# A change to a kernel

A Trainium2 kernel in Tile. Each change is traced through the code before it is run; then its result is given, and at the end why.

## The inputs

From the reference program:

~~~python
D_MODEL = 2048
BATCH = 1
SEQ = 256
DEPTH = 1
MIX_WIDTH = D_MODEL // 2
N_BRANCHES = 3
EPS = 1e-6
CHUNK = 128
GM_WIDTH = MIX_WIDTH
GM_GROUP_CH = 128
GM_GROUPS = GM_WIDTH // GM_GROUP_CH
S5_WIDTH = MIX_WIDTH
S5_GROUP_CH = 16
S5_GROUPS = S5_WIDTH // S5_GROUP_CH
S5_STATE = 64
DT_MIN = 1e-3
DT_MAX = 1e-1
SB_WIDTH = MIX_WIDTH
SB_HEAD_DIM = 128
SB_HEADS = SB_WIDTH // SB_HEAD_DIM
SB_BLOCK = 128
PROJ_COLS = 2 * GM_WIDTH + S5_WIDTH + 3 * SB_WIDTH + N_BRANCHES * D_MODEL
D_FF = 4 * D_MODEL
kernel_name = "hybrid_gated_gmlp_s5_stickbreak"
~~~

The reference program's inputs, by name, type and shape:

~~~text
x: float32 [1, 256, 2048]
norm1_g: float32 [1, 2048]
w_in: float32 [1, 2048, 12288]
b_gate: float32 [1, 3, 2048]
gm_norm_g: float32 [1, 1024]
gm_w_s: float32 [1, 8, 128, 128]
gm_b_s: float32 [1, 8, 128]
s5_lambda_re: float32 [1, 64, 64]
s5_lambda_im: float32 [1, 64, 64]
s5_log_dt: float32 [1, 64]
s5_b_re: float32 [1, 64, 64, 16]
s5_b_im: float32 [1, 64, 64, 16]
s5_c_re: float32 [1, 64, 16, 64]
s5_c_im: float32 [1, 64, 16, 64]
s5_d: float32 [1, 1024]
s5_w_glu: float32 [1, 1024, 1024]
s5_b_glu: float32 [1, 1024]
w_branch: float32 [1, 3, 1024, 2048]
w_out: float32 [1, 2048, 2048]
norm2_g: float32 [1, 2048]
w_mlp_in: float32 [1, 2048, 8192]
w_mlp_out: float32 [1, 8192, 2048]
final_g: float32 [2048]
~~~

## The kernel

This version passes the check below.

~~~python
import math
from contextlib import ExitStack
import numpy as np
import concourse.bass as bass
import concourse.tile as tile
from concourse import mybir
from concourse._compat import with_exitstack
F32 = mybir.dt.float32
F32R = mybir.dt.float32r
I32 = mybir.dt.int32
AF = mybir.ActivationFunctionType
ALU = mybir.AluOpType
AX = mybir.AxisListType
P = 128
D = 2048
T = 256
NT = T // P
KT = D // P
MIX = 1024
MT = MIX // P
FF = 8192
NPAIR = 32
EPS = 1e-6
NACT = 32
NWARM = 6
NWARM2 = 3
NRAW = 4
MANUAL = [getattr(mybir.EngineType, n) for n in ("PE", "DVE", "Activation", "SP")]
UNIT_NS = 2560.0
NCRED = 2
MAGIC = 12582912.0
C_G1, C_G2, C_BG, C_GM, C_D, C_GLU = 0, 16, 32, 80, 88, 96
NCOLS = 104
class Split:
    def __init__(self, ctx, nkt, name):
        self.ctx, self.name = ctx, name
        self.t = [None] * (nkt // 2)
    def pair(self, i):
        if self.t[i] is None:
            self.t[i] = self.ctx.a4([P, 2, 2, T], F32R, f"{self.name}{i}")
        return self.t[i]
    def hi(self, kt):
        return self.pair(kt // 2)[:, kt % 2, 0, :]
    def lo(self, kt):
        return self.pair(kt // 2)[:, kt % 2, 1, :]
class Ctx:
    pass
class Metered:
    def __init__(self, eng):
        self.eng, self.spent = eng, 0.0
    def __getattr__(self, name):
        fn = getattr(self.eng, name)
        def call(*a, **kw):
            o = kw.get("out", a[0] if a else None)
            n = 1
            for d in o.shape[1:]:
                n *= d
            if name == "tensor_reduce":
                n = 16
            fast = name in ("tensor_scalar", "memset", "tensor_copy")
            self.spent += (180 if n <= 128 else 65) + n * (0.52 if fast else 1.042)
            return fn(*a, **kw)
        return call
@with_exitstack
def hybrid_trunk(
    ctx: ExitStack,
    tc: tile.TileContext,
    x: bass.AP,
    w_in: bass.AP,
    w_br: bass.AP,
    w_out: bass.AP,
    w_glu: bass.AP,
    w_m1: bass.AP,
    w_m2: bass.AP,
    cols: bass.AP,
    final_g: bass.AP,
    gm_ws: bass.AP,
    gm_bs: bass.AP,
    s5_par: bass.AP,
    s5_b: bass.AP,
    s5_c: bass.AP,
    out: bass.AP,
):
    nc = tc.nc
    V, S, G, PE = Metered(nc.vector), nc.scalar, nc.gpsimd, nc.tensor
    ctx.enter_context(tc.manual_schedule(engines=set(MANUAL)))
    const = ctx.enter_context(tc.tile_pool(name="const", bufs=1))
    acts = ctx.enter_context(tc.tile_pool(name="acts", bufs=NACT))
    wraw = ctx.enter_context(tc.tile_pool(name="wraw", bufs=NRAW))
    whi = ctx.enter_context(tc.tile_pool(name="whi", bufs=4))
    wlo = ctx.enter_context(tc.tile_pool(name="wlo", bufs=4))
    s5w = ctx.enter_context(tc.tile_pool(name="s5w", bufs=2))
    dram = ctx.enter_context(tc.tile_pool(name="dram", bufs=1, space=bass.MemoryType.DRAM))
    ps_mm = ctx.enter_context(tc.tile_pool(name="ps_mm", bufs=4, space=bass.MemoryType.PSUM))
    ps_sd = ctx.enter_context(tc.tile_pool(name="ps_sd", bufs=4, space=bass.MemoryType.PSUM))
    env = Ctx()
    def a4(shape, dt, name):
        return acts.tile(shape, dt, tag="a4", name=name)
    env.a4 = a4
    def cst(shape, name, dt=F32):
        return const.tile(shape, dt, tag=name, name=name)
    def t2k(shape, name):
        return s5w.tile(shape, F32, tag="t2k", name=name)
    def side(name):
        return ps_sd.tile([P, 512], F32, tag="sd", name=name)
    units = []
    def add_units(src, g, k0, k1):
        r = []
        for ku in range(k0, k1):
            r.append(len(units))
            units.append(src[g, ku])
        return r
    plan = []
    for kind, i, g in (("s5", 0, 4), ("s5", 1, 5), ("q", 0, 6), ("k", 0, 8), ("v", 0, 10),
                       ("q", 1, 7), ("k", 1, 9), ("v", 1, 11),
                       ("vg", 0, 2), ("vg", 1, 3), ("u", 0, 0), ("u", 1, 1)):
        plan.append((kind, i, add_units(w_in, g, 0, 8)))
    for d in range(4):
        for n in (2, 0):
            plan.append((f"gate{n}", d, add_units(w_in, 12 + 4 * n + d, 0, 8)))
            plan.append((f"br{n}", d, add_units(w_br[n], d, 0, 4)))
    for d in range(4):
        plan.append(("gate1", d, add_units(w_in, 12 + 4 + d, 0, 8)))
    for i in range(2):
        plan.append(("glu", i, add_units(w_glu, i, 0, 4)))
    for d in range(4):
        plan.append(("br1", d, add_units(w_br[1], d, 0, 4)))
    for i in range(4):
        plan.append(("out", i, add_units(w_out, i, 0, 8)))
    for q in range(4):
        for i in range(4):
            plan.append(("m1", (q, i), add_units(w_m1, 4 * q + i, 0, 8)))
        for i in range(4):
            plan.append(("m2", (q, i), add_units(w_m2, i, 8 * q, 8 * q + 8)))
    raws, loaded = [], {}
    def dma_to(n, parts=1):
        while len(raws) <= min(n, len(units) - 1):
            u = len(raws)
            raw = wraw.tile([P, 2, 512], F32, tag="raw", name=f"raw{u}")
            w = 2 // parts
            for k in range(0, 2, w):
                nc.sync.dma_start(raw[:, k:k + w, :], units[u][:, k:k + w, :])
            raws.append(raw)
    nconv = [0]
    def conv_to(n, parts=1):
        while nconv[0] <= min(n, len(units) - 1):
            u = nconv[0]
            dma_to(u)
            raw = raws[u]
            raws[u] = None
            if u >= len(units) - 4:
                hi, lo = (a4([P, 2, 512], F32R, f"{n_}{u}") for n_ in ("hi", "lo"))
            else:
                hi = whi.tile([P, 2, 512], F32R, tag="hi", name=f"hi{u}")
                lo = wlo.tile([P, 2, 512], F32R, tag="lo", name=f"lo{u}")
            w = 2 // parts
            for j in range(parts):
                k = slice(j * w, j * w + w)
                S.copy(hi[:, k, :], raw[:, k, :])
                V.tensor_sub(lo[:, k, :], raw[:, k, :], hi[:, k, :].bitcast(F32))
            loaded[u] = (hi, lo)
            nconv[0] += 1
    BAR = "bar"
    tasks = []
    credit = [0.0]
    def pump():
        credit[0] = min(credit[0] + UNIT_NS - V.spent, NCRED * UNIT_NS)
        V.spent = 0.0
        for ent in list(tasks):
            while credit[0] > V.spent:
                try:
                    c = next(ent[1])
                except StopIteration:
                    tasks.remove(ent)
                    break
                if c == BAR:
                    break
    def drain(name):
        for ent in list(tasks):
            if ent[0] == name:
                for _ in ent[1]:
                    pass
                tasks.remove(ent)
    def spawn(name, gen, front=True):
        tasks.insert(0 if front else len(tasks), (name, gen))
    slot = [0]
    late = []
    def flush():
        due = [f for n, f in late if n <= slot[0]]
        late[:] = [e for e in late if e[0] > slot[0]]
        for f in due:
            f()
    def later(n, f):
        late.append((slot[0] + n, f))
    def begin_unit(u, lead):
        dma_to(u + 5)
        conv_to(u + lead)
        flush()
        return loaded.pop(u)
    def end_unit():
        pump()
        slot[0] += 1
    def run_T(us, src, evac, lead=3, mid=None, delay=1):
        ps = [ps_mm.tile([P, 2, T], F32, tag="mm", name=f"mm{us[0]}_{b}") for b in range(2)]
        nk = len(us)
        for i, u in enumerate(us):
            hi, lo = begin_unit(u, lead)
            for nb in range(4):
                po = ps[nb // 2][:, nb % 2, :]
                for k in range(2):
                    kt = 2 * i + k
                    wh = hi[:, k, nb * P:(nb + 1) * P]
                    PE.matmul(po, lhsT=wh, rhs=src.hi(kt), start=kt == 0 and nb % 2 == 0, stop=False)
                    PE.matmul(po, lhsT=wh, rhs=src.lo(kt), start=False, stop=False)
                if nb == 1 and mid is not None:
                    mid(i)
            for nb in range(4):
                po = ps[nb // 2][:, nb % 2, :]
                for k in range(2):
                    kt = 2 * i + k
                    PE.matmul(po, lhsT=lo[:, k, nb * P:(nb + 1) * P], rhs=src.hi(kt), start=False,
                              stop=kt == 2 * nk - 1 and nb % 2 == 1)
            if i == nk - 1:
                for b in range(2):
                    late.append((slot[0] + delay, lambda b=b: evac(b, ps[b])))
                flush()
            end_unit()
    def run_N(us, src, evac):
        ps = [ps_mm.tile([P, 512], F32, tag="mm", name=f"mm{us[0]}_{tt}") for tt in range(NT)]
        nk = len(us)
        for i, u in enumerate(us):
            hi, lo = begin_unit(u, 3)
            for part in range(2):
                for tt in range(NT):
                    for k in range(2):
                        kt = 2 * i + k
                        xh = src.hi(kt)[:, tt * P:(tt + 1) * P]
                        xl = src.lo(kt)[:, tt * P:(tt + 1) * P]
                        if part == 0:
                            PE.matmul(ps[tt], lhsT=xh, rhs=hi[:, k, :], start=kt == 0, stop=False)
                            PE.matmul(ps[tt], lhsT=xl, rhs=hi[:, k, :], start=False, stop=False)
                        else:
                            PE.matmul(ps[tt], lhsT=xh, rhs=lo[:, k, :], start=False,
                                      stop=kt == 2 * nk - 1)
            if i == nk - 1:
                for tt in range(NT):
                    late.append((slot[0] + 1, lambda tt=tt: evac(tt, ps[tt])))
            end_unit()
    def run_last(us, src, evac):
        w = []
        nk = len(us)
        for tt, c0, c1 in ((0, 0, 512), (1, 0, 256), (1, 256, 512)):
            ps = ps_mm.tile([P, 512], F32, tag="mm", name=f"mml{tt}_{c0}")
            po = ps[:, 0:c1 - c0]
            for kt in range(2 * nk):
                if kt % 2 == 0 and tt == 0:
                    w.append(begin_unit(us[kt // 2], 7))
                    slot[0] += 1
                hi, lo = (t[:, kt % 2, c0:c1] for t in w[kt // 2])
                xh = src.hi(kt)[:, tt * P:(tt + 1) * P]
                xl = src.lo(kt)[:, tt * P:(tt + 1) * P]
                PE.matmul(po, lhsT=xh, rhs=hi, start=kt == 0, stop=False)
                PE.matmul(po, lhsT=xh, rhs=lo, start=False, stop=False)
                PE.matmul(po, lhsT=xl, rhs=hi, start=False, stop=kt == 2 * nk - 1)
            evac(tt, c0, c1, po)
    def inv_rms(ss, n, name):
        w = ss.shape[1]
        s = cst([P, w], name + "_s")
        V.tensor_reduce(out=s, in_=ss, axis=AX.X, op=ALU.add)
        V.tensor_scalar(out=s, in0=s, scalar1=1.0 / n, scalar2=EPS, op0=ALU.mult, op1=ALU.add)
        r = cst([P, w], name + "_r")
        G.tensor_tensor(r, s, mhalf[:, 0:w], ALU.pow)
        return r
    def sumsq(src, acc, junk):
        S.activation(junk, src, AF.Square, accum_out=acc)
    def split1(dst, kt, src):
        S.copy(dst.hi(kt), src)
        V.tensor_sub(dst.lo(kt), src, dst.hi(kt).bitcast(F32))
    def split2(dst, i, src):
        t = dst.pair(i)
        S.copy(t[:, :, 0, :], src)
        V.tensor_sub(t[:, :, 1, :], src, t[:, :, 0, :].bitcast(F32))
    def transposes(chunk, half, name):
        pts = []
        for j in range(2):
            pt = side(f"{name}_{j}")
            for tt in range(NT):
                PE.transpose(pt[:, tt * P:(tt + 1) * P],
                             chunk[:, tt, (2 * half + j) * P:(2 * half + j + 1) * P], ident)
            pts.append(pt)
        return pts
    def split_scaled(pts, dst, kt0, gcol):
        for j, pt in enumerate(pts):
            kt = kt0 + j
            sc = colv[:, gcol + kt:gcol + kt + 1]
            S.activation(dst.hi(kt), pt[:, :T], AF.Copy, scale=sc)
            V.scalar_tensor_tensor(out=dst.lo(kt), in0=pt[:, :T], scalar=sc,
                                   in1=dst.hi(kt).bitcast(F32), op0=ALU.mult, op1=ALU.subtract)
    xt = [a4([P, NT, 512], F32, f"x{c}") for c in range(4)]
    def load_x(c, lo=0, hi=512):
        nc.sync.dma_start(xt[c][:, :, lo:hi],
                          x[:, c * 512 + lo:c * 512 + hi].rearrange("(a p) c -> p a c", p=P))
    load_x(0, 0, 256)
    dma_to(0, parts=2)
    load_x(0, 256, 512)
    dma_to(1)
    load_x(1)
    dma_to(2)
    load_x(2)
    dma_to(3)
    load_x(3)
    mhalf = cst([P, NT], "mhalf")
    V.memset(mhalf, -0.5)
    S.copy(cst([P, NT], "warm"), mhalf)
    colv = cst([P, NCOLS], "colv")
    S.dma_start(colv, cols)
    par = cst([P, 3, NPAIR], "par")
    S.dma_start(par, s5_par)
    ones = cst([P, P], "ones")
    G.memset(ones, 1.0)
    ident = cst([P, P], "ident")
    G.affine_select(out=ident, in_=ones, pattern=[[1, P]], compare_op=ALU.is_equal,
                    fill=0.0, base=0, channel_multiplier=-1)
    nones = cst([P, P], "nones")
    G.memset(nones, -1.0)
    ntri = cst([P, P], "ntri")
    G.affine_select(out=ntri, in_=nones, pattern=[[-1, P]], compare_op=ALU.is_gt,
                    fill=0.0, base=0, channel_multiplier=1)
    pw = side("pwarm")
    wz = cst([P, P], "wz")
    V.memset(wz, 0.0)
    def warm(n):
        for i in range(n):
            PE.matmul(pw[:, 0:P], lhsT=wz, rhs=wz, start=True, stop=True)
    warm(NWARM)
    xs = Split(env, KT, "xs")
    ss1 = cst([P, NT, 4], "ss1")
    ssv = cst([P, NT, 2], "ssv")
    ss2 = cst([P, NT, 4], "ss2")
    ss3 = cst([P, NT, 5], "ss3")
    V.memset(ss3, 0.0)
    rbc = cst([P, T], "rbc")
    r1 = []
    def x_half(i):
        c, half = divmod(i, 2)
        pt = transposes(xt[c], half, f"xt{i}")
        if i == 0:
            warm(NWARM2)
        split_scaled(pt, xs, 2 * i, C_G1)
    def norm1_sums():
        for c in range(4):
            for tt in range(NT):
                sumsq(xt[c][:, tt, :], ss1[:, tt, c:c + 1], xt[c][:, tt, :])
            yield BAR
        yield from norm1_rows()
    def norm1_rows():
        r1.append(inv_rms(ss1, D, "r1"))
        yield BAR
        diag = [t2k([P, P], f"diag{tt}") for tt in range(NT)]
        for tt in range(NT):
            V.tensor_scalar(out=diag[tt], in0=ident, scalar1=r1[0][:, tt:tt + 1], scalar2=None, op0=ALU.mult)
        yield BAR
        pr = side("prow")
        for tt in range(NT):
            PE.matmul(pr[:, tt * P:(tt + 1) * P], lhsT=ones, rhs=diag[tt], start=True, stop=True)
        yield BAR
        S.copy(rbc, pr[:, :T])
    s5x = [a4([P, 4, T], F32, f"s5x{i}") for i in range(2)]
    gs = Split(env, MT, "gs")
    ud = dram.tile([P, MT, 2, T], F32R, name="ud")
    bd = dram.tile([P, MT, 2, 2 * P], F32R, name="bd")
    st = {}
    def s5_split_b():
        for i in range(2):
            br = a4([P, 4, 2 * P], F32, f"br{i}")
            S.dma_start(br, s5_b[:, 4 * i:4 * i + 4])
            yield BAR
            yield BAR
            hi = a4([P, 4, 2 * P], F32R, f"bh{i}")
            lo = a4([P, 4, 2 * P], F32R, f"bl{i}")
            S.copy(hi, br)
            V.tensor_sub(lo, br, hi.bitcast(F32))
            yield 1135
            yield BAR
            G.dma_start(bd[:, 4 * i:4 * i + 4, 0, :], hi)
            G.dma_start(bd[:, 4 * i:4 * i + 4, 1, :], lo)
    def s5_split_u(i):
        hi = a4([P, 4, T], F32R, f"uh{i}")
        lo = a4([P, 4, T], F32R, f"ul{i}")
        S.copy(hi, s5x[i])
        V.tensor_sub(lo, s5x[i], hi.bitcast(F32))
        yield 1135
        yield BAR
        G.dma_start(ud[:, 4 * i:4 * i + 4, 0, :], hi)
        G.dma_start(ud[:, 4 * i:4 * i + 4, 1, :], lo)
    def dve_exp(dst, src, name):
        sh = list(src.shape)
        def tmp(n, dt=F32):
            return s5w.tile(sh, dt, tag="e" + n, name=f"{name}_{n}", bufs=1)
        xc, n, r, p, n1 = tmp("x"), tmp("n"), tmp("r"), tmp("p"), tmp("m")
        V.tensor_scalar(out=xc, in0=src, scalar1=-104.0, scalar2=89.0, op0=ALU.max, op1=ALU.min)
        V.tensor_scalar(out=n, in0=xc, scalar1=1.4426950408889634, scalar2=MAGIC, op0=ALU.mult, op1=ALU.add)
        V.tensor_scalar(out=n, in0=n, scalar1=-MAGIC, scalar2=None, op0=ALU.add)
        V.scalar_tensor_tensor(out=r, in0=n, scalar=-0.693359375, in1=xc, op0=ALU.mult, op1=ALU.add)
        V.scalar_tensor_tensor(out=r, in0=n, scalar=2.12194440e-4, in1=r, op0=ALU.mult, op1=ALU.add)
        yield 500
        V.tensor_scalar(out=p, in0=r, scalar1=1.0 / 5040, scalar2=None, op0=ALU.mult)
        for f in (720, 120, 24, 6, 2, 1):
            V.scalar_tensor_tensor(out=p, in0=p, scalar=1.0 / f, in1=r, op0=ALU.add, op1=ALU.mult)
        V.tensor_scalar(out=p, in0=p, scalar1=1.0, scalar2=None, op0=ALU.add)
        yield 800
        V.tensor_scalar(out=n1, in0=n, scalar1=0.5, scalar2=MAGIC, op0=ALU.mult, op1=ALU.add)
        V.tensor_scalar(out=n1, in0=n1, scalar1=-MAGIC, scalar2=None, op0=ALU.add)
        V.tensor_sub(n, n, n1)
        for i, m in enumerate((n1, n)):
            e = tmp(f"i{i}", I32)
            V.tensor_scalar(out=e, in0=m, scalar1=8388608.0, scalar2=127.0 * 8388608.0,
                            op0=ALU.mult, op1=ALU.add)
            V.tensor_mul(p if i == 0 else dst, p, e.bitcast(F32))
        yield 700
    def s5_prep():
        lre, lim, ldt = par[:, 0, :], par[:, 1, :], par[:, 2, :]
        sh = [P, NPAIR]
        def tl(n):
            return cst(sh, "s5_" + n)
        dt, mag, a, b = tl("dt"), tl("mag"), tl("a"), tl("b")
        yield from dve_exp(dt, ldt, "edt")
        V.tensor_mul(a, lre, dt)
        yield from dve_exp(mag, a, "emag")
        V.tensor_mul(a, lim, dt)
        V.tensor_scalar(out=b, in0=a, scalar1=0.15915494309189535, scalar2=MAGIC, op0=ALU.mult, op1=ALU.add)
        V.tensor_scalar(out=b, in0=b, scalar1=-MAGIC, scalar2=None, op0=ALU.add)
        for c in (-6.28125, -0.0019350051879882812, -3.019916050561733e-07):
            V.scalar_tensor_tensor(out=a, in0=b, scalar=c, in1=a, op0=ALU.mult, op1=ALU.add)
        V.tensor_scalar(out=a, in0=a, scalar1=-3.1415925, scalar2=3.1415925, op0=ALU.max, op1=ALU.min)
        cs = cst([P, 2, NPAIR], "s5_cs")
        sh_ = tl("shalf")
        yield 700
        yield BAR
        S.activation(cs[:, 1, :], a, AF.Sin)
        S.activation(sh_, a, AF.Sin, scale=0.5)
        yield BAR
        V.tensor_mul(sh_, sh_, sh_)
        V.tensor_scalar(out=cs[:, 0, :], in0=sh_, scalar1=-2.0, scalar2=1.0, op0=ALU.mult, op1=ALU.add)
        nre, nim, den = tl("nre"), tl("nim"), tl("den")
        V.tensor_mul(nre, mag, cs[:, 0, :])
        V.tensor_scalar(out=nre, in0=nre, scalar1=-1.0, scalar2=None, op0=ALU.add)
        V.tensor_mul(nim, mag, cs[:, 1, :])
        V.tensor_mul(den, lre, lre)
        V.tensor_mul(a, lim, lim)
        V.tensor_add(den, den, a)
        V.reciprocal(den, den)
        yield 1000
        kre, kim = tl("kre"), tl("kim")
        V.tensor_mul(kre, nre, lre)
        V.tensor_mul(a, nim, lim)
        V.tensor_add(kre, kre, a)
        V.tensor_mul(kre, kre, den)
        V.tensor_mul(kim, nim, lre)
        V.tensor_mul(a, nre, lim)
        V.tensor_sub(kim, kim, a)
        V.tensor_mul(kim, kim, den)
        yield 800
        e1 = a4([P, 2, NPAIR, 16], F32, "e1")
        e16 = a4([P, 2, NPAIR, 8], F32, "e16")
        t1 = s5w.tile([P, 2, NPAIR, 8], F32, tag="T1", name="et1", bufs=1)
        t2 = s5w.tile([P, 2, NPAIR, 8], F32, tag="T2", name="et2", bufs=1)
        def unit_len():
            V.tensor_mul(t1[:, :, :, 0], cs, cs)
            V.tensor_add(a, t1[:, 0, :, 0], t1[:, 1, :, 0])
            V.tensor_scalar(out=a, in0=a, scalar1=-0.5, scalar2=1.5, op0=ALU.mult, op1=ALU.add)
            V.tensor_mul(cs, cs, a[:, None, :].to_broadcast([P, 2, NPAIR]))
        unit_len()
        for e, ms in ((e1, (1, 2, 4, 8)), (e16, (1, 2, 4))):
            V.memset(e[:, 0, :, 0:1], 1.0)
            V.memset(e[:, 1, :, 0:1], 0.0)
            for m in ms:
                bc = [P, 2, NPAIR, m]
                v1, v2, e0 = t1[:, :, :, 0:m], t2[:, :, :, 0:m], e[:, :, :, 0:m]
                V.tensor_mul(v1, e0, cs[:, 0:1, :, None].to_broadcast(bc))
                V.tensor_mul(v2, e0, cs[:, 1:2, :, None].to_broadcast(bc))
                V.tensor_sub(e[:, 0, :, m:2 * m], v1[:, 0], v2[:, 1])
                V.tensor_add(e[:, 1, :, m:2 * m], v1[:, 1], v2[:, 0])
                yield 300 + 100 * m
                b2 = [P, 2, NPAIR]
                u1, u2 = t1[:, :, :, 0], t2[:, :, :, 0]
                V.tensor_mul(u1, cs, cs[:, 0:1, :].to_broadcast(b2))
                V.tensor_mul(u2, cs, cs[:, 1:2, :].to_broadcast(b2))
                V.tensor_sub(cs[:, 0, :], u1[:, 0], u2[:, 1])
                V.tensor_add(cs[:, 1, :], u1[:, 1], u2[:, 0])
                unit_len()
                yield 900
        st.update(mag=mag, kre=kre, kim=kim, e1=e1, e16=e16, e128=cs)
    def s5_run():
        mag, kre, kim, e1, e16, e128 = (st[n] for n in ("mag", "kre", "kim", "e1", "e16", "e128"))
        bu_of, cks, cts, st_of, bs_of, tab, py, pbs, tmp = {}, {}, {}, {}, {}, {}, {}, {}, {}
        bdv = bd.rearrange("(i p) h s c -> p h s i c", p=32)
        udv = ud.rearrange("(i p) h s c -> p h s i c", p=32)
        def stack(ch):
            h, c = divmod(ch, 2)
            bs = s5w.tile([P, 2, 2 * P], F32R, tag="bs", name=f"bs{ch}")
            su = s5w.tile([P, 2, T], F32R, tag="su", name=f"su{ch}")
            for blk in range(3):
                rows = slice(32 * blk, 32 * blk + 32)
                G.dma_start(bs[rows], bdv[:, h, blk % 2, 2 * c:2 * c + 2])
                G.dma_start(su[rows], udv[:, h, blk // 2, 2 * c:2 * c + 2])
            bs_of[ch], st_of[ch] = bs, su
            if c == 1:
                ct = s5w.tile([P, 2, 4, 32], F32, tag="ct", name=f"ct{h}", bufs=1)
                S.dma_start(ct, s5_c[:, h])
                cts[h] = ct
        def bu_mm(ch):
            su, bs = st_of.pop(ch), bs_of.pop(ch)
            pbs[ch] = []
            for j in range(2):
                pb = side(f"pb{ch}_{j}")
                for ri in range(2):
                    PE.matmul(pb[:, ri * T:(ri + 1) * T], lhsT=bs[0:96, j, ri * P:(ri + 1) * P],
                              rhs=su[0:96, j, :], start=True, stop=True)
                pbs[ch].append(pb)
        def bu_evac(ch):
            bu = a4([P, 2, 2, T], F32, f"bu{ch}")
            for j, pb in enumerate(pbs.pop(ch)):
                S.copy(bu[:, :, j, :], pb.rearrange("p (r t) -> p r t", r=2))
            bu_of[ch] = bu
        def make_ck(h):
            ct = cts.pop(h)
            ck = s5w.tile([P, 2, 4, 32], F32, tag="ck", name=f"ck{h}")
            u1 = s5w.tile([P, 2, 4, 32], F32, tag="T1", name=f"cu1_{h}", bufs=1)
            u2 = s5w.tile([P, 2, 4, 32], F32, tag="T2", name=f"cu2_{h}", bufs=1)
            js = slice(4 * h, 4 * h + 4)
            bc = [P, 2, 4, 32]
            V.tensor_mul(u1, ct, kre[:, None, js, None].to_broadcast(bc))
            V.tensor_mul(u2, ct, kim[:, None, js, None].to_broadcast(bc))
            V.tensor_sub(ck[:, 0], u1[:, 0], u2[:, 1])
            f = "p j c -> p (j c)"
            V.scalar_tensor_tensor(out=ck[:, 1].rearrange(f), in0=u1[:, 1].rearrange(f), scalar=-1.0,
                                   in1=u2[:, 0].rearrange(f), op0=ALU.mult, op1=ALU.subtract)
            cks[h] = ck
        def table_a(ch):
            j0 = 2 * ch
            cs = tab[ch] = a4([P, 2, 2, T], F32, f"cs{ch}")
            t1 = s5w.tile([P, 2, 2, P], F32, tag="T1", name=f"tt1_{ch}", bufs=1)
            t2 = s5w.tile([P, 2, 2, P], F32, tag="T2", name=f"tt2_{ch}", bufs=1)
            bc = [P, 2, 8, 16]
            def hi_(ri):
                return e16[:, ri, j0:j0 + 2, :, None].to_broadcast(bc)
            def lo_(ri):
                return e1[:, ri, j0:j0 + 2, None, :].to_broadcast(bc)
            def v4(t, ri):
                return t[:, ri].rearrange("p j (a b) -> p j a b", a=8)
            for ri in range(2):
                V.tensor_mul(v4(t1, ri), hi_(0), lo_(ri))
                V.tensor_mul(v4(t2, ri), hi_(1), lo_(ri))
                yield 670
            V.tensor_sub(cs[:, 0, :, 0:P], t1[:, 0], t2[:, 1])
            V.tensor_add(cs[:, 1, :, 0:P], t1[:, 1], t2[:, 0])
            yield 670
        def table_b(ch):
            cs = tab[ch]
            m = tmp[ch] = t2k([P, 2, 2, P], f"td{ch}")
            for j in range(2):
                jj = 2 * ch + j
                for ri in range(2):
                    S.activation(m[:, ri, j, :], cs[:, 1, j, 0:P], AF.Copy, scale=e128[:, 1 - ri, jj:jj + 1])
        def table_c(ch):
            cs, m = tab[ch], tmp.pop(ch)
            for j in range(2):
                jj = 2 * ch + j
                for ri in range(2):
                    V.scalar_tensor_tensor(out=cs[:, ri, j, P:T], in0=cs[:, 0, j, 0:P],
                                           scalar=e128[:, ri, jj:jj + 1], in1=m[:, ri, j, :],
                                           op0=ALU.mult, op1=ALU.add if ri else ALU.subtract)
                yield 400
        def rotate(cs, z, sign):
            t1 = s5w.tile([P, 2, 2, T], F32, tag="T1", name="rt1", bufs=1)
            t2 = s5w.tile([P, 2, 2, T], F32, tag="T2", name="rt2", bufs=1)
            f1 = "p r j t -> p r (j t)"
            bc = [P, 2, 2 * T]
            csf = cs.rearrange(f1)
            zf = z.rearrange(f1)
            V.tensor_mul(t1.rearrange(f1), zf, csf[:, 0:1, :].to_broadcast(bc))
            yield 1135
            V.tensor_mul(t2.rearrange(f1), zf, csf[:, 1:2, :].to_broadcast(bc))
            yield 1135
            if sign > 0:
                V.tensor_sub(z[:, 0], t1[:, 0], t2[:, 1])
                yield 600
                V.tensor_add(z[:, 1], t1[:, 1], t2[:, 0])
                yield 600
            else:
                V.tensor_add(z[:, 0], t1[:, 0], t2[:, 1])
                yield 600
                V.tensor_sub(z[:, 1], t1[:, 1], t2[:, 0])
                yield 600
        def y_mm(h):
            py[h] = side(f"py{h}")
            s = [bu_of.pop(2 * h + c) for c in range(2)]
            for ri in range(2):
                for i in range(4):
                    PE.matmul(py[h][32 * i:32 * i + 32, :T], lhsT=cks[h][:, ri, i, :],
                              rhs=s[i // 2][:, ri, i % 2, :], start=ri == 0, stop=ri == 1,
                              tile_position=(0, 32 * i))
        def y_evac(h):
            y = s5x[h // 4][:, h % 4, :]
            V.scalar_tensor_tensor(out=y, in0=y, scalar=colv[:, C_D + h:C_D + h + 1],
                                   in1=py.pop(h)[:, :T], op0=ALU.mult, op1=ALU.add)
            S.activation(y, y, AF.Gelu_apprx_tanh)
            yield 0
        stack(0)
        yield from table_a(0)
        yield BAR
        stack(1)
        table_b(0)
        yield BAR
        bu_mm(0)
        yield from table_c(0)
        yield BAR
        bu_evac(0)
        for ch in range(16):
            yield BAR
            if ch + 2 < 16:
                stack(ch + 2)
            if ch + 1 < 16:
                bu_mm(ch + 1)
            if ch > 0 and ch % 2 == 0:
                y_mm(ch // 2 - 1)
            yield BAR
            if ch + 1 < 16:
                bu_evac(ch + 1)
            if ch > 0 and ch % 2 == 0:
                yield from y_evac(ch // 2 - 1)
            yield from rotate(tab[ch], bu_of[ch], -1)
            if ch + 1 < 16:
                yield from table_a(ch + 1)
            for j in range(2):
                jj = 2 * ch + j
                for ri in range(2):
                    z = bu_of[ch][:, ri, j, :]
                    V.tensor_tensor_scan(out=z, data0=mag[:, jj:jj + 1].to_broadcast([P, T]), data1=z,
                                         initial=0.0, op0=ALU.mult, op1=ALU.add)
                yield 700
            if ch + 1 < 16:
                table_b(ch + 1)
            yield from rotate(tab.pop(ch), bu_of[ch], 1)
            if ch % 2 == 0:
                make_ck(ch // 2)
                yield 1200
            if ch + 1 < 16:
                yield from table_c(ch + 1)
        yield BAR
        yield BAR
        y_mm(7)
        yield BAR
        yield from y_evac(7)
        yield BAR
        for i in range(4):
            split2(gs, i, s5x[i // 2][:, 2 * (i % 2):2 * (i % 2) + 2, :])
            yield 0
    qT, kT, vN = [None, None], [None, None], [None, None]
    yc = Split(env, MT, "yc")
    def attention(half):
        scale = 1.0 / math.sqrt(P)
        fl = "p e b t -> p (e b t)"
        for hb in (2 * half, 2 * half + 1):
            hs = (2 * hb, 2 * hb + 1)
            pz = []
            for h in hs:
                q, k = qT[h // 4][:, h % 4, :], kT[h // 4][:, h % 4, :]
                p = side(f"pz{h}")
                PE.matmul(p[:, 0:T], lhsT=k[:, 0:P], rhs=q, start=True, stop=True)
                PE.matmul(p[:, T:T + P], lhsT=k[:, P:T], rhs=q[:, P:T], start=True, stop=True)
                pz.append(p)
            yield BAR
            za = a4([P, 2, 3, P], F32, f"za{hb}")
            le = a4([P, 2, 3, P], F32, f"le{hb}")
            for e in range(2):
                S.activation(za[:, e].rearrange("p b t -> p (b t)"), pz[e][:, 0:T + P], AF.Copy, scale=scale)
                G.affine_select(out=za[:, e, 0:3:2, :], in_=za[:, e, 0:3:2, :], pattern=[[0, 2], [1, P]],
                                compare_op=ALU.is_gt, fill=-1e30, base=0, channel_multiplier=-1)
            yield BAR
            sp = a4([P, 2, 3, P], F32, f"sp{hb}")
            zf, lf, sf = za.rearrange(fl), le.rearrange(fl), sp.rearrange(fl)
            S.activation(lf, zf, AF.Abs)
            S.activation(lf, lf, AF.Exp, scale=-1.0)
            S.activation(lf, lf, AF.Ln, bias=1.0)
            yield BAR
            yield BAR
            V.scalar_tensor_tensor(out=sf, in0=zf, scalar=0.0, in1=lf, op0=ALU.max, op1=ALU.add)
            V.scalar_tensor_tensor(out=zf, in0=zf, scalar=0.0, in1=lf, op0=ALU.min, op1=ALU.subtract)
            yield 1700
            yield BAR
            pcs = []
            for e, h in enumerate(hs):
                pc = side(f"pc{h}")
                PE.matmul(pc[:, 0:T], lhsT=ntri, rhs=sp[:, e, 0:2, :].rearrange("p b t -> p (b t)"),
                          start=True, stop=False)
                PE.matmul(pc[:, P:T], lhsT=nones, rhs=sp[:, e, 2, :], start=False, stop=True)
                PE.matmul(pc[:, T:T + P], lhsT=ntri, rhs=sp[:, e, 2, :], start=True, stop=True)
                pcs.append(pc)
            yield BAR
            for e in range(2):
                V.tensor_add(le[:, e].rearrange("p b t -> p (b t)"), pcs[e][:, 0:T + P],
                             za[:, e].rearrange("p b t -> p (b t)"))
            S.activation(lf, lf, AF.Exp)
            yield 1000
            yield BAR
            v = vN[hb // 2]
            pys = []
            for e, h in enumerate(hs):
                p = side(f"pyc{h}")
                c0 = (h % 4) * P
                PE.matmul(p[:, 0:T], lhsT=v[:, 0, c0:c0 + P],
                          rhs=le[:, e, 0:2, :].rearrange("p b t -> p (b t)"), start=True, stop=False)
                PE.matmul(p[:, P:T], lhsT=v[:, 1, c0:c0 + P], rhs=le[:, e, 2, :], start=False, stop=True)
                pys.append(p)
            yield BAR
            for e, h in enumerate(hs):
                split1(yc, h, pys[e][:, 0:T])
            yield 700
    uT, vg = [None, None], [None, None]
    ya = Split(env, MT, "ya")
    gm = {}
    def gmlp_load():
        ws = a4([P, MT, P], F32, "ws")
        S.dma_start(ws, gm_ws)
        bs = a4([P, MT, P], F32, "bs")
        S.dma_start(bs, gm_bs.partition_broadcast(P))
        gm.update(ws=ws, bs=bs)
    def gmlp():
        ws, bs = gm["ws"], gm["bs"]
        G.affine_select(out=ws, in_=ws, pattern=[[0, MT], [1, P]], compare_op=ALU.is_ge, fill=0.0,
                        base=0, channel_multiplier=-1)
        rv = inv_rms(ssv, MIX, "rv")
        yield 200
        yield BAR
        for g in range(2):
            for tt in range(NT):
                V.tensor_scalar(out=vg[g][:, tt, :], in0=vg[g][:, tt, :], scalar1=rv[:, tt:tt + 1],
                                scalar2=None, op0=ALU.mult)
            yield 700
        yield BAR
        while "u" not in gm:
            yield BAR
        for i in range(MT // 2):
            pm = side(f"pm{i}")
            pv = pm.rearrange("p (g c t) -> p g c t", g=2, c=NT)
            for e in range(2):
                g = 2 * i + e
                c0 = (g % 4) * P
                for c in range(NT):
                    PE.matmul(pv[:, e, c, :], lhsT=vg[g // 4][:, c, c0:c0 + P], rhs=ws[:, g, :],
                              start=True, stop=True)
            yield BAR
            m = t2k([P, 2, T], f"gmix{i}")
            for e in range(2):
                g = 2 * i + e
                V.scalar_tensor_tensor(out=m[:, e, :].rearrange("p (c t) -> p c t", c=NT), in0=pv[:, e],
                                       scalar=colv[:, C_GM + g:C_GM + g + 1],
                                       in1=bs[:, g:g + 1, :].to_broadcast([P, NT, P]),
                                       op0=ALU.mult, op1=ALU.add)
            g = 2 * i
            V.tensor_mul(m, m, uT[g // 4][:, g % 4:g % 4 + 2, :])
            yield 1300
            split2(ya, i, m)
            yield 600
    merged, gate, x2, st2, ffs, fg = {}, {}, [], {}, {}, []
    yb = Split(env, MT, "yb")
    ms = Split(env, KT, "ms")
    xs2 = Split(env, KT, "xz")
    def finish(tt):
        r = inv_rms(ss3[:, tt:tt + 1, :], D, f"r3_{tt}")
        for c in range(4):
            v = x2[c][:, tt, :]
            if c != 1:
                V.tensor_scalar(out=v, in0=v, scalar1=r, scalar2=None, op0=ALU.mult)
            else:
                S.activation(v, v, AF.Copy, scale=r)
            nc.sync.dma_start(out[tt * P:(tt + 1) * P, c * 512:(c + 1) * 512], v)
    b2t = [P, 2, T]
    rb = rbc[:, None, :].to_broadcast(b2t)
    def do_proj(kind, i, us):
        dsts = {"s5": s5x, "q": qT, "k": kT, "u": uT}[kind]
        def ev(b, ps):
            if dsts[i] is None:
                dsts[i] = a4([P, 4, T], F32, f"{kind}{i}")
            dst = dsts[i]
            o = dst[:, 2 * b:2 * b + 2, :]
            V.tensor_mul(o, ps, rb)
            if kind == "u":
                def act():
                    S.activation(o, o, AF.Gelu_apprx_tanh)
                    if i == 1 and b == 1:
                        gm["u"] = True
                later(1, act)
            if kind == "s5" and b == 1:
                spawn(f"su{i}", s5_split_u(i))
                if i == 1:
                    spawn("s5", s5_go(), front=False)
        run_T(us, xs, ev)
    def s5_go():
        while any(n in ("s5p", "s5b", "su0", "su1") for n, _ in tasks):
            yield BAR
        for _ in range(3):
            yield BAR
        yield from s5_run()
    def do_nat(kind, i, us):
        dsts = vN if kind == "v" else vg
        def ev(tt, ps):
            if tt == 0:
                dsts[i] = a4([P, NT, 512], F32, f"{kind}{i}")
            dst = dsts[i]
            S.activation(dst[:, tt, :], ps, AF.Gelu_apprx_tanh if kind == "vg" else AF.Copy,
                         scale=r1[0][:, tt:tt + 1])
            if kind == "vg":
                sumsq(dst[:, tt, :], ssv[:, tt, i:i + 1], ps)
            if kind == "v" and tt == 1:
                spawn(f"att{i}", attention(i))
            if kind == "vg" and i == 1 and tt == 1:
                spawn("gmlp", gmlp())
        if kind == "vg" and i == 1:
            gmlp_load()
        run_N(us, xs, ev)
    def do_gate(n, d, us):
        def ev(b, ps):
            if b == 0:
                gate[n, d] = a4([P, 4, T], F32, f"gate{n}_{d}")
            gt = gate[n, d]
            V.tensor_mul(gt[:, 2 * b:2 * b + 2, :], ps, rb)
            def act():
                for nb in (2 * b, 2 * b + 1):
                    c = C_BG + 16 * n + 4 * d + nb
                    S.activation(gt[:, nb, :], gt[:, nb, :], AF.Sigmoid, bias=colv[:, c:c + 1])
            later(1 + b, act)
        run_T(us, xs, ev)
    def do_branch(n, d, us):
        if n != 1:
            drain({2: "att1", 0: "gmlp"}[n])
        def ev(b, ps):
            gt = gate[n, d]
            if n == 2:
                merged[d] = gt
            g = gt[:, 2 * b:2 * b + 2, :]
            m = merged[d][:, 2 * b:2 * b + 2, :]
            V.tensor_mul(g, g, ps)
            if n != 2:
                V.tensor_add(m, m, g)
            if n == 1:
                split2(ms, 2 * d + b, m)
        run_T(us, {2: yc, 0: ya, 1: yb}[n], ev)
    def do_glu(i, us):
        if i == 0:
            drain("s5")
        def ev(b, ps):
            t = t2k([P, 2, T], f"glu{i}_{b}")
            for e in range(2):
                c = C_GLU + 4 * i + 2 * b + e
                S.activation(t[:, e, :], ps[:, e, :], AF.Sigmoid, bias=colv[:, c:c + 1])
            V.tensor_mul(t, t, s5x[i][:, 2 * b:2 * b + 2, :])
            split2(yb, 2 * i + b, t)
        run_T(us, gs, ev, delay=0)
    def do_out(c, us):
        t = a4([P, NT, 512], F32, f"x2_{c}")
        S.dma_start(t, x[:, c * 512:(c + 1) * 512].rearrange("(a p) c -> p a c", p=P))
        x2.append(t)
        def ev(tt, ps):
            V.tensor_add(t[:, tt, :], t[:, tt, :], ps)
            sumsq(t[:, tt, :], ss2[:, tt, c:c + 1], ps)
            if tt == 1:
                spawn(f"tr{c}", tr())
                if c == 3:
                    spawn("r2", rr(), front=False)
        def tr():
            for half in range(2):
                yield BAR
                pts = transposes(t, half, f"zt{c}_{half}")
                yield BAR
                split_scaled(pts, xs2, 4 * c + 2 * half, C_G2)
                yield 800
        def rr():
            r2 = inv_rms(ss2, D, "r2")
            rsq = st2["rsq"] = cst([P, NT], "rsq")
            yield BAR
            V.tensor_mul(rsq, r2, r2)
        run_N(us, ms, ev)
    def do_m1(q, i, us):
        if i == 0:
            ffs[q] = Split(env, 16, f"ff{q}_")
        def ev(b, ps):
            t = t2k([P, 2, T], f"relu{q}_{i}_{b}")
            S.activation(t, ps, AF.Relu)
            def square():
                V.tensor_mul(t, t, t)
                split2(ffs[q], 2 * i + b, t)
            later(1, square)
        run_T(us, xs2, ev)
    def do_m2(q, c, us):
        if q == 3 and c == 0:
            for j in range(2):
                f = a4([P, 2, 512], F32, f"fg{j}")
                S.dma_start(f, final_g[j * 1024:(j + 1) * 1024].rearrange("(a c) -> a c", a=2)
                            .partition_broadcast(P))
                fg.extend((f[:, 0, :], f[:, 1, :]))
        def ev_at(tt, c0, c1, ps):
            v = x2[c][:, tt, c0:c1]
            V.scalar_tensor_tensor(out=v, in0=ps, scalar=st2["rsq"][:, tt:tt + 1], in1=v,
                                   op0=ALU.mult, op1=ALU.add)
            if q == 3:
                part = c + (c0 > 0)
                sumsq(v, ss3[:, tt, part:part + 1], ps)
                V.tensor_mul(v, v, fg[c][:, c0:c1])
                if c == 3 and c1 == 512:
                    finish(tt)
        if (q, c) == (3, 3):
            run_last(us, ffs[q], ev_at)
        else:
            run_N(us, ffs[q], lambda tt, ps: ev_at(tt, 0, 512, ps))
    for kind, arg, us in plan:
        if kind == "s5" and arg == 0:
            x_half(0)
            conv_to(0, parts=2)
            def ev0(b, ps):
                V.tensor_mul(s5x[0][:, 2 * b:2 * b + 2, :], ps, rb)
                if b == 1:
                    spawn("su0", s5_split_u(0))
            def mid0(i):
                if i == 0:
                    x_half(1)
                elif i in (1, 3, 5):
                    x_half(i + 1)
                    conv_to(i + 1)
                    x_half(i + 2)
                conv_to(max(i + 1, {4: 6, 5: 7, 6: 8, 7: 10}.get(i, 0)))
                if i == 6:
                    spawn("rows", norm1_sums())
                if i == 7:
                    spawn("s5p", s5_prep(), front=False)
                    spawn("s5b", s5_split_b(), front=False)
            run_T(us, xs, ev0, lead=0, mid=mid0, delay=8)
        elif kind in ("s5", "q", "k", "u"):
            do_proj(kind, arg, us)
        elif kind in ("v", "vg"):
            do_nat(kind, arg, us)
        elif kind.startswith("gate"):
            do_gate(int(kind[4]), arg, us)
        elif kind.startswith("br"):
            do_branch(int(kind[2]), arg, us)
        elif kind == "glu":
            do_glu(arg, us)
        elif kind == "out":
            do_out(arg, us)
        elif kind == "m1":
            do_m1(*arg, us)
        else:
            do_m2(*arg, us)
def _tiles(w):
    k, n = w.shape
    return np.ascontiguousarray(w.reshape(k // 256, 2, P, n // 512, 512).transpose(3, 0, 2, 1, 4))
def _cols(v):
    return v.reshape(-1, P).T
def _layout(x, norm1_g, w_in, b_gate, gm_norm_g, gm_w_s, gm_b_s, s5_lambda_re, s5_lambda_im, s5_log_dt,
            s5_b_re, s5_b_im, s5_c_re, s5_c_im, s5_d, s5_w_glu, s5_b_glu, w_branch, w_out, norm2_g,
            w_mlp_in, w_mlp_out, final_g):
    a = {}
    a["x"] = x.reshape(T, D)
    a["w_in"] = _tiles(w_in[0])
    a["w_br"] = np.stack([_tiles(w_branch[0, n]) for n in range(3)])
    a["w_out"] = _tiles(w_out[0])
    a["w_glu"] = _tiles(s5_w_glu[0])
    a["w_m1"] = _tiles(w_mlp_in[0])
    a["w_m2"] = _tiles(w_mlp_out[0])
    a["cols"] = np.concatenate([_cols(norm1_g[0]), _cols(norm2_g[0]), _cols(b_gate[0]), _cols(gm_norm_g[0]),
                                _cols(s5_d[0]), _cols(s5_b_glu[0])], axis=1)
    a["final_g"] = final_g
    a["gm_ws"] = gm_w_s[0].transpose(2, 0, 1)
    a["gm_bs"] = gm_b_s[0]
    def states(v):
        return v.reshape(NPAIR, P).T
    par = np.empty((P, 3, NPAIR), np.float32)
    par[:, 0] = states(s5_lambda_re[0])
    par[:, 1] = states(s5_lambda_im[0])
    par[:, 2] = states(np.broadcast_to(s5_log_dt[0][:, None], (64, 64)))
    a["s5_par"] = par
    b = np.zeros((4, 2, 16, 8, 2, 2, 64), np.float32)
    c = np.zeros((2, 64, 8, 2, 4, 2, 16), np.float32)
    for ri, (bb, cc) in enumerate(((s5_b_re, s5_c_re), (s5_b_im, s5_c_im))):
        bb = bb[0].reshape(8, 4, 2, 64, 16)
        cc = cc[0].reshape(8, 4, 2, 16, 64)
        for r in range(2):
            b[:, r, :, :, ri, r, :] = bb[:, :, r].transpose(1, 3, 0, 2)
            c[r, :, :, ri, :, r, :] = cc[:, :, r].transpose(3, 0, 1, 2)
    a["s5_b"] = b.reshape(P, 8, 2 * P)
    a["s5_c"] = c.reshape(P, 8, 2, 4, 32)
    return {n: np.ascontiguousarray(v) for n, v in a.items()}
def kernel(**inputs):
    import concourse.bacc as _bacc
    from concourse.bass_utils import run_bass_kernel_spmd as _run
    nc = _bacc.Bacc("TRN2", target_bir_lowering=False, num_devices=1)
    arrays = {f"in_{n}": v for n, v in _layout(**{n: np.asarray(v) for n, v in inputs.items()}).items()}
    args = {n[3:]: nc.dram_tensor(n, v.shape, mybir.dt.from_np(v.dtype), kind="ExternalInput").ap()
            for n, v in arrays.items()}
    args["out"] = nc.dram_tensor("out_0", (T, D), F32, kind="ExternalOutput").ap()
    with tile.TileContext(nc) as tc:
        hybrid_trunk(tc, **args)
    r = _run(nc, [arrays], core_ids=[0])
    return r.results[0]["out_0"].reshape(1, T, D)
~~~

## The check

Each version is built for the chip and then run in the instruction-level simulator with its race detector on. The run must end, and the outputs must be finite and agree with the reference within bounds. A version can fail by a data race, a semaphore race, a deadlock, NaN or inf, wrong values, a read of memory that it has not written, or a refusal by the build. The simulator fills memory that was never written with NaN and refuses most reads of bytes that still belong to an earlier tile. Tile gives a tile its slot at its first write; tiles of one tag take their slots in the order in which the code first writes them, while other ready work may be reordered; a deadlock over slots is found when the kernel is built.

## Change 1, to the kernel above

~~~diff
--- before.py
+++ after.py
@@ -43,6 +43,8 @@
         return self.pair(kt // 2)[:, kt % 2, 0, :]
     def lo(self, kt):
         return self.pair(kt // 2)[:, kt % 2, 1, :]
+    def both(self, kt):
+        return self.pair(kt // 2)[:, kt % 2].rearrange("p h t -> p (h t)")
 class Ctx:
     pass
 class Metered:
@@ -91,7 +93,7 @@
     wlo = ctx.enter_context(tc.tile_pool(name="wlo", bufs=4))
     s5w = ctx.enter_context(tc.tile_pool(name="s5w", bufs=2))
     dram = ctx.enter_context(tc.tile_pool(name="dram", bufs=1, space=bass.MemoryType.DRAM))
-    ps_mm = ctx.enter_context(tc.tile_pool(name="ps_mm", bufs=4, space=bass.MemoryType.PSUM))
+    ps_mm = ctx.enter_context(tc.tile_pool(name="ps_mm", bufs=2, space=bass.MemoryType.PSUM))
     ps_sd = ctx.enter_context(tc.tile_pool(name="ps_sd", bufs=4, space=bass.MemoryType.PSUM))
     env = Ctx()
     def a4(shape, dt, name):
@@ -128,8 +130,8 @@
     for i in range(4):
         plan.append(("out", i, add_units(w_out, i, 0, 8)))
     for q in range(4):
-        for i in range(4):
-            plan.append(("m1", (q, i), add_units(w_m1, 4 * q + i, 0, 8)))
+        for i in range(8):
+            plan.append(("m1", (q, i), add_units(w_m1, 8 * q + i, 0, 4)))
         for i in range(4):
             plan.append(("m2", (q, i), add_units(w_m2, i, 8 * q, 8 * q + 8)))
     raws, loaded = [], {}
@@ -200,8 +202,27 @@
     def end_unit():
         pump()
         slot[0] += 1
+    def two_banks(name):
+        return ps_mm.tile([P, 2, 512], F32, tag="mm", name=name)
+    def run_W(us, src, evac):
+        pt = two_banks(f"mm{us[0]}")
+        last = 4 * len(us) - 1
+        for i, u in enumerate(us):
+            hi, lo = (w.rearrange("p a (b c) -> p (a b) c", b=2) for w in begin_unit(u, 3))
+            for nb in range(2):
+                for k in range(4):
+                    PE.matmul(pt[:, nb, :], lhsT=hi[:, k, nb * P:(nb + 1) * P], rhs=src.both(4 * i + k),
+                              start=4 * i + k == 0, stop=False)
+            for nb in range(2):
+                for k in range(4):
+                    PE.matmul(pt[:, nb, T:], lhsT=lo[:, k, nb * P:(nb + 1) * P], rhs=src.hi(4 * i + k),
+                              start=False, stop=4 * i + k == last)
+            if i == len(us) - 1:
+                later(1, lambda: evac(pt))
+            end_unit()
     def run_T(us, src, evac, lead=3, mid=None, delay=1):
-        ps = [ps_mm.tile([P, 2, T], F32, tag="mm", name=f"mm{us[0]}_{b}") for b in range(2)]
+        pt = two_banks(f"mm{us[0]}")
+        ps = [pt[:, b, :].rearrange("p (e t) -> p e t", e=2) for b in range(2)]
         nk = len(us)
         for i, u in enumerate(us):
             hi, lo = begin_unit(u, lead)
@@ -226,7 +247,8 @@
                 flush()
             end_unit()
     def run_N(us, src, evac):
-        ps = [ps_mm.tile([P, 512], F32, tag="mm", name=f"mm{us[0]}_{tt}") for tt in range(NT)]
+        pt = two_banks(f"mm{us[0]}")
+        ps = [pt[:, tt, :] for tt in range(NT)]
         nk = len(us)
         for i, u in enumerate(us):
             hi, lo = begin_unit(u, 3)
@@ -250,8 +272,9 @@
         w = []
         nk = len(us)
         for tt, c0, c1 in ((0, 0, 512), (1, 0, 256), (1, 256, 512)):
-            ps = ps_mm.tile([P, 512], F32, tag="mm", name=f"mml{tt}_{c0}")
-            po = ps[:, 0:c1 - c0]
+            if c0 == 0:
+                pt = two_banks(f"mml{tt}")
+            po = pt[:, 1 if c0 else 0, 0:c1 - c0]
             for kt in range(2 * nk):
                 if kt % 2 == 0 and tt == 0:
                     w.append(begin_unit(us[kt // 2], 7))
@@ -871,11 +894,10 @@
                 if c == 3:
                     spawn("r2", rr(), front=False)
         def tr():
+            pts = [transposes(t, half, f"zt{c}_{half}") for half in range(2)]
             for half in range(2):
                 yield BAR
-                pts = transposes(t, half, f"zt{c}_{half}")
-                yield BAR
-                split_scaled(pts, xs2, 4 * c + 2 * half, C_G2)
+                split_scaled(pts[half], xs2, 4 * c + 2 * half, C_G2)
                 yield 800
         def rr():
             r2 = inv_rms(ss2, D, "r2")
@@ -886,14 +908,15 @@
     def do_m1(q, i, us):
         if i == 0:
             ffs[q] = Split(env, 16, f"ff{q}_")
-        def ev(b, ps):
-            t = t2k([P, 2, T], f"relu{q}_{i}_{b}")
-            S.activation(t, ps, AF.Relu)
+        def ev(ps):
+            t = t2k([P, 2, T], f"relu{q}_{i}")
+            S.copy(t, ps[:, :, T:])
+            V.tensor_add(t, ps[:, :, :T], t)
             def square():
-                V.tensor_mul(t, t, t)
-                split2(ffs[q], 2 * i + b, t)
+                V.scalar_tensor_tensor(out=t, in0=t, scalar=0.0, in1=t, op0=ALU.max, op1=ALU.mult)
+                split2(ffs[q], i, t)
             later(1, square)
-        run_T(us, xs2, ev)
+        run_W(us, xs2, ev)
     def do_m2(q, c, us):
         if q == 3 and c == 0:
             for j in range(2):
@@ -956,6 +979,10 @@
 def _tiles(w):
     k, n = w.shape
     return np.ascontiguousarray(w.reshape(k // 256, 2, P, n // 512, 512).transpose(3, 0, 2, 1, 4))
+def _tiles_T(w):
+    k, n = w.shape
+    t = np.ascontiguousarray(w.reshape(k // 512, 4, P, n // 256, 256).transpose(3, 0, 2, 1, 4))
+    return t.reshape(n // 256, k // 512, P, 2, 512)
 def _cols(v):
     return v.reshape(-1, P).T
 def _layout(x, norm1_g, w_in, b_gate, gm_norm_g, gm_w_s, gm_b_s, s5_lambda_re, s5_lambda_im, s5_log_dt,
@@ -967,7 +994,7 @@
     a["w_br"] = np.stack([_tiles(w_branch[0, n]) for n in range(3)])
     a["w_out"] = _tiles(w_out[0])
     a["w_glu"] = _tiles(s5_w_glu[0])
-    a["w_m1"] = _tiles(w_mlp_in[0])
+    a["w_m1"] = _tiles_T(w_mlp_in[0])
     a["w_m2"] = _tiles(w_mlp_out[0])
     a["cols"] = np.concatenate([_cols(norm1_g[0]), _cols(norm2_g[0]), _cols(b_gate[0]), _cols(gm_norm_g[0]),
                                 _cols(s5_d[0]), _cols(s5_b_glu[0])], axis=1)
~~~

### Trace

1. Hunks in order.
 - `Split.both(kt)`: a view of `pair(kt//2)[:, kt%2]`, hi and lo joined, [P, 512].
 - `ps_mm` goes to `bufs=2`.
 - The m1 plan has 8 groups of 4 units per q.
 - New `two_banks` ([P,2,512] F32) and `run_W`.
 - `run_T`, `run_N` and `run_last` take views of two-bank tiles, tag "mm".
 - `tr()` issues all four transposed tiles (tag "sd") before its first BAR.
 - `do_m1` evacuates with a copy and an add, then squares with max/mult.
 - `_tiles_T` gives the host layout of `w_m1`.

2. PSUM space. A `two_banks` tile is 2*512*4 = 4096 bytes per partition, two banks. Two slots make 4 banks and "sd" takes 4, so 8 of 8, as before. `pt[:, nb, :]` is 512 fp32, exactly one bank, so no matmul output crosses a bank.

3. `run_T`/`run_N` views. `ps[b] = pt[:, b, :]` split as (e t) is the old [P,2,T] in its own bank. `start=kt == 0 and nb % 2 == 0` still fires once per bank, and the other half finds its bits clear and overwrites. Could the coarser release starve a run? The longest hold is the first run with `delay=8`: its last unit is slot 7, so its evac is due at slot 15, in `begin_unit` of the second run's last unit. The third run writes its tile at slot 16, after both reads in code. Later runs evacuate during the next run's first unit, and glu at once. Two slots suffice.

4. `run_last`. `mml0` takes one slot and `mml1` the other, that of m2 (3,2). The latter's evac is late by one slot and runs in the first `begin_unit` of `run_last`, before `mml1` is written. The third piece has c0=256 and uses `pt[:, 1, 0:256]`, whose start clears bank 1 only. DVE and ACT may still be working on bank 0 then, but that is another bank. Closed.

5. Weight layout. `_tiles_T` reshapes to (kb, j, p, nb, c) and transposes to (nb, kb, p, j, c), with j of 4 and c of 256. As [P,2,512], offset a*512+b*256+c equals (2a+b)*256+c, so `"p a (b c) -> p (a b) c"` recovers j = 2a+b. The merged strides, 512 and 256 with b=2, are uniform. Row tile kt = 4*ku + j, matching `src.both(4 * i + k)`. Group index `8 * q + i` reaches 31 of 32 and ku reaches 3 of 4. Units per q remain 32, so the `len(units) - 4` rule still covers the last m2 group.

6. `run_W` sums. For i=0, k=0, each nb starts its own bank over 512 columns: 0:256 receive hi*x_hi and 256:512 receive hi*x_lo. Then `pt[:, nb, T:]` adds lo*x_hi onto columns whose bits are set. The last trip, i=3, k=3, gives 15 = `last`, so stop comes only on the T: part. Is a stop on a subset a problem? By the Trainium skill's PSUM page the last flag has no observable effect on hardware, and the data are complete. Every matmul here is F32R by F32R with at most 512 moving columns.

7. `both` contiguity. The pair is [P,2,2,T]; fixing kt%2 leaves strides T and 1 over (h, t), which merge into 512 contiguous elements. Hi is written by `S.activation(dst.hi(kt)...)` and lo by the DVE in `split_scaled`. The remaining question is timing.

8. Is `xs2` written before `run_W` reads it? The old run reached kt 12 at unit 6; the new one reads kt 12..15 at unit 3. Call the last out unit slot s. Its evacs flush in m1 unit 0 (s+1), spawning tr3 in front and r2 behind. Unit 0 reads kt 0..3 and its pump runs the four transposes, then BAR. Unit 1 reads kt 4..7; its pump runs half 0 (kt 12, 13), passes `yield 800`, and meets BAR. Unit 2 reads kt 8..11; its pump runs half 1 (kt 14, 15). Unit 3 reads 12..15, so it is just in time if every pump has credit.

9. Credit at those pumps. A unit's conversion costs 65+1024*1.042 = 1132, leaving about +1428 per unit. An out run adds 2*598 of evac and 4*332 of tr work, so it nets about +8900 over 8 units, and the cap is 5120. A debt left by `drain("s5")` is the only way to be negative. Net recovery from glu (about 6.6k), br1 (8.4k) and four out runs (35k) is about 50k. The scan work is about 12.3k for each of 16 channels, 197k in all. The roughly 200 units before glu offer about 285k, less perhaps 95k of other DVE work, so the leftover should be far below 50k. At m1 unit 0 the pump sees 5120+2560-1132-1197, capped at 5120. r2 spends about 380 in unit 0, and half 0 about 664 in unit 1. Each pump stays positive. The order closes, with no pump to spare.

10. The four "sd" tiles. tr holds all four slots until its splits. Could another task's PE write block on them, with the conversions on ACT stuck behind it? After `drain("s5")`, `"att1"` and `"gmlp"`, no other task uses "sd" in the out phase. Successive trs are 8 units apart and each ends by its third pump when credit is positive. tr0 is the one nearest a debt: recovery before it is about 26k, with 8 units of slack besides. r2 uses no PSUM. An estimate closes this one rather than a line.

11. Removing the first BAR in tr: the transposes read `t`, written by `V.tensor_add` in the same unit's flush, earlier in code and on tracked tiles. PE only waits for it.

12. `do_m1` evac. `S.copy(t, ps[:, :, T:])` reads two banks with one instruction, which the Trainium skill's advanced details allow on trn2. `V.tensor_add(t, ps[:, :, :T], t)` has one PSUM input and one SBUF input, within the PSUM page's limit. ACT and DVE touch the same banks, but the add reads `t`, so it waits for the copy. PE is then on the other slot. `max(t,0)*t` is relu squared. The t2k tile is released by `split2` a unit later, and the next is written about four units on.

13. `ffs` use. `split2(ffs[q], i, t)` for i 0..7 fills the 8 pairs; column group 8q+i covers two kt, matching m2 rows 2048q+128kt. The last square lands in m2 unit 1's flush, and kt 14 is read in unit 7. Live a4 tiles around m1 are x2 4, xz 8 and ff 8, with at most another ff 8, so 28 of 32. No new a4 tile is added.

14. Weighing. Layout, accumulation and slot turnover all close on printed lines. The riskiest new access is unit 3 of the first `run_W` reading kt 14 and 15. It is closed by `split_scaled(pts[half], ...)` in unit 2's pump, given the capped credit. If that credit were in debt, the read would precede its write; the sums make this unlikely. A pass is forecast.

Verdict before the run: it passes the check (chance of passing: 87 in 100).

### Result

The version passed the check. It also gave the right result on a Trainium2 chip.

## Why change 1 passed

A near version read memory that it had not written, or went out of bounds:

~~~text
RuntimeError: Attempt to read data for sbuf tensor xz7_9781 (id: 1232) accessed memory that's potentially conflicting with
  - s5x1_133 (line 100, id: 29)
~~~

From that version to this one:

~~~diff
--- before.py
+++ after.py
@@ -895,9 +895,8 @@
                     spawn("r2", rr(), front=False)
         def tr():
+            pts = [transposes(t, half, f"zt{c}_{half}") for half in range(2)]
             for half in range(2):
                 yield BAR
-                pts = transposes(t, half, f"zt{c}_{half}")
-                yield BAR
-                split_scaled(pts, xs2, 4 * c + 2 * half, C_G2)
+                split_scaled(pts[half], xs2, 4 * c + 2 * half, C_G2)
                 yield 800
         def rr():
~~~

The tightest place is unit 3 of the first `run_W`. With `src.both(4 * i + k)`, i=3, it reads kt 12 to 15, which are `xz6` and `xz7`, while the last `tr()` is spawned only in unit 0's flush.

In the new `tr()`, unit 0's pump issues the transposes into all four "sd" tiles and stops at a BAR. Unit 1's pump splits half 0, and unit 2's splits half 1. `split_scaled(pts[half], ...)` therefore writes `xz7` in code before unit 3 reads it, provided no pump lacks credit; the pass shows that none did.

The near version differs only in `tr()`. Its two BARs per half take one pump each: unit 0 stops at once, unit 1 transposes half 0, unit 2 splits it, unit 3 transposes half 1, and unit 4 splits it. Unit 3's matmuls come first and read `xz7` before any write. The message names just that tile, `xz7_9781`; its conflict with `s5x1_133` fits an unwritten tile whose bytes belonged to an earlier one.

The deciding rule comes from the code: one BAR costs one pump, and a read issued in an earlier unit cannot depend on a write issued later. The message confirms its effect.

The trace in hindsight. The forecast was right. Step 8 decided it: pumps of units 0, 1 and 2 place half 1's split before unit 3, "with no pump to spare" as step 9 adds. The near version, whose half 1 split comes only in unit 4's pump, fails there. Two statements were too broad, and nothing turned on either. In step 5 the `len(units) - 4` rule covers only the last four of the last m2 group's eight units, as it did before. In step 9 `drain("s5")` is not the only way to a debt, since `while credit[0] > V.spent` is tested only before a step, so a step may overdraw.

Recounted: 1132 per conversion, 1428 left per unit, about 8900 per out run, 12.3k per scan channel, 28 a4 tiles.

Step 9 rested partly on a guess, "perhaps 95k of other DVE work", and step 10 on an estimate. The pass settles the credit doubt at units 0 to 2 in step 9, and shows that step 10's four held "sd" tiles caused no deadlock.

To carry over. When a change makes a consumer reach its operand in fewer units, count the pumps and BARs of the task that writes the operand, and check that the last write is issued in a unit before the read.
